# A change to a kernel

A Trainium2 kernel in Tile. Each change is traced through the code before it is run; then its result is given, and at the end why.

## The inputs

From the reference program:

~~~python
D_MODEL = 1024
BATCH = 1
SEQ = 256
DEPTH = 4
HEAD_DIM = 64
ROT_DIM = HEAD_DIM // 4
ROPE_THETA = 500000.0
N_MIXERS = 3
A_HEADS = D_MODEL // HEAD_DIM
A_KV_HEADS = 4
A_WINDOW = 128
WIN_BLK = 128
B_HEADS = D_MODEL // HEAD_DIM
B_GROUPS = ((128, 1), (512, 4), (2048, 16))
C_HEADS = D_MODEL // HEAD_DIM
MOBA_BLOCK = 256
MOBA_TOPK = 3
MOBA_QCHUNK = 16
D_FF = ((8 * D_MODEL + 3 * 256 - 1) // (3 * 256)) * 256
DN_ALPHA = (2 * DEPTH) ** 0.25
DN_BETA = (8 * DEPTH) ** -0.25
LN_EPS = 1e-5
NEG = -1e30
DEPTH_2 = 2
MEM_TOKENS = 256
N_BRANCH = 4
BRANCH_DIM = 512
CONV_DIM = 512
CONV_WIDTH = 3
DSA_HEADS = 8
DSA_HEAD_DIM = 64
IDX_HEADS = 8
IDX_DIM = 64
TOPK_MAX = 256
Q_BLOCK = 128
HG_HEADS = 4
HG_DK = 128
HG_DV = 128
HG_CHUNK = 64
MEM_HEADS = 4
MEM_HEAD_DIM = 128
ROT_DIM_2 = DSA_HEAD_DIM // 4
FFN_DIM = ((8 * D_MODEL // 3 + 255) // 256) * 256
EPS = 1e-6
IN_COLS = sum(SPLIT_SIZES)
_drawn_inputs = setup_inputs
def setup_inputs(seed=0):
    out = dict(first_inputs(seed))
    for name, value in second_inputs(seed + 1).items():
        if name != "x":
            out[name + "_2"] = value
    return out
def setup_inputs(seed=0):
    import zlib
    import numpy as np
    out = dict(_drawn_inputs(seed))
    spreads = {}
    factors = {'a_b_qkv': 2.876,
     'a_sinks': 5.562,
     'dsa_q_norm_2': 8.0,
     'dsa_k_norm_2': 8.0,
     'hgrn_lower_bounds_2': 4.111,
     'hgrn_out_norm_2': 5.581,
     'mem_norm_2': 8.0,
     'mem_q_norm_2': 8.0,
     'mem_k_norm_2': 8.0,
     'norm_ffn_2': 2.752}
    for name, (base, spread) in spreads.items():
        noise = np.random.default_rng([zlib.crc32(name.encode()), seed]).standard_normal(out[name].shape)
        drawn = base * np.exp(spread * noise) if base else spread * noise
        out[name] = __import__('jax').numpy.asarray(drawn.astype(out[name].dtype))
    for name, factor in factors.items():
        out[name] = (out[name] * factor).astype(out[name].dtype)
    return out
~~~

## The kernel

This version passes the check below. Parts that the changes do not touch are left out, as marked.

~~~python
import heapq
from contextlib import ExitStack
import numpy as np
import concourse.bass as bass
import concourse.tile as tile
from concourse import bacc, bass_utils, mybir
F32 = mybir.dt.float32
F32R = mybir.dt.float32r
I32 = mybir.dt.int32
AF = mybir.ActivationFunctionType
ALU = mybir.AluOpType
AX = mybir.AxisListType
P = 128
S = 256
D = 1024
NT = S // P
KT = D // P
HD = 64
DFF = 2816
DEPTH = 4
DEPTH_2 = 2
ALPHA = float((2 * DEPTH) ** 0.25)
LN_EPS = 1e-5
EPS = 1e-6
NEG = -1e30
RAW = 4
WSP = 8
SLACK = 150.0
PELAT = 200.0
SB = 217
PV = 135
LAGS = {"a": 4, "bc": 3, "out": 5, "ffn": 2, "end": 6, "in": 5, "out2": 3}
ENDCH = 4
HOT = "iq"
ORD = ("idx", "iq", "dq", "mq", "cx", "cc", "cb")
BC = 2
LOW = 0
LNS = ("bn", "bn")
AUTO = -200.0
OCT = 1
QUADS = 2
SCA = 600.0
SCN = 2
PTN = 2
MM = 3
XT = 8
PATIENCE = 3000.0
ONLY0 = False
STOCK = 4
SLOTS = 14
class Event:
    def __init__(self, flow):
        self.flow, self.time, self.waiters = flow, None, []
    def set(self, time=None):
        self.time = self.flow.cur if time is None else time
        for g in self.waiters:
            self.flow.at(self.time, g)
        self.waiters = []
class Buf:
    def __init__(self, slots, t):
        self.slots, self.t, self.also = slots, t, None
    def __getitem__(self, k):
        return self.t[k]
    def free(self, time=None):
        f = self.slots.flow
        f.at(f.cur if time is None else time, lambda: self.slots.release(self.t))
        if self.also:
            self.also.free(time)
class Slots:
    def __init__(self, flow, n, make, back=None):
        self.flow, self.n, self.make, self.back, self.waiters = flow, n, make, back, []
    def want(self, *args):
        return (self, args)
    def two(self, *args):
        return (self, (2, args))
    def take(self, args):
        if args and args[0] == 2:
            return [self.take(args[1]) for _ in range(2)] if self.n > 1 else None
        if self.n > 0:
            self.n -= 1
            return Buf(self, self.make(*args))
    def release(self, t):
        if self.back:
            self.back(t)
        self.n += 1
        while self.waiters:
            got = self.take(self.waiters[0][1])
            if got is None:
                break
            self.flow.resume(self.waiters.pop(0)[0], got)
class Flow:
    LAT = 250.0
    def __init__(self):
        self.now = self.cur = 0.0
        self.heap, self.asks, self.seq = [], [], 0
        self.busy = dict(act=0.0, dve=0.0, pool=0.0, dma=0.0)
        self.table = None
        self.idle = {"act": [], "dve": []}
        self.cold, self.spans = True, []
        self.urgent = self.stock = self.lag = 0
        self.soon, self.limit = False, 4
    def at(self, time, what):
        self.seq += 1
        heapq.heappush(self.heap, (time, self.seq, what))
    def spawn(self, gen):
        self.at(self.cur, gen)
    def resume(self, gen, value=None):
        try:
            while True:
# ... lines 110 to 130 left out
                else:
                    slots, args = got
                    if not slots.waiters:
                        value = slots.take(args)
                        if value is not None:
                            continue
                    slots.waiters.append((gen, args))
                return
        except StopIteration:
            pass
    def rank(self, ask):
        r = ask[0]
        if r == (5, 0) and self.lag > self.limit:
            r = (6, 0)
        elif r[0] == 5 and r[1] >= NT and self.soon:
            r = (4, r[1])
        return r, ask[1]
# ... lines 148 to 178 left out
    def op(self, eng, ns):
        end = max(self.busy[eng], self.cur) + ns
        self.busy[eng] = end
        return end + self.LAT
    def act(self, n, table=None):
        ns = n / 1.2 + 120
        if table is not None and table != self.table:
            self.table = table
            ns += 1300
        return self.op("act", ns)
    def dve(self, n):
        return self.op("dve", n / 0.96 + 75)
    def pool(self, n):
        return self.op("pool", n * 2.1 + 120)
    def pe(self, ns):
        while self.spans and self.spans[0][1] < self.now - 3413:
            self.spans.pop(0)
        share = sum(b - max(a, self.now - 3413) for a, b in self.spans) / 3413
        self.cold = share < 0.97 if self.cold else share < 0.35
        if self.cold:
            ns *= 2
        if self.spans and self.spans[-1][1] == self.now:
            self.spans[-1][1] += ns
        else:
            self.spans.append([self.now, self.now + ns])
        self.now += ns
        self.cur = self.now
        return self.now + PELAT
class Parts:
    def __init__(self, h, l, evs=(), levs=()):
        self.h, self.l, self.evs, self.levs = h, l, evs, levs
    def free(self):
        self.h.free()
        self.l.free()
class Piece:
    def __init__(self, flow, srcs):
        self.srcs, self.hready, self.ready, self.users = srcs, Event(flow), Event(flow), NT
        self.buf = None
    def used(self, t):
        f = self.ready.flow
        if self.users == NT:
            f.stock -= 1
        if t < NT:
            f.lag += 1 - 2 * t
        self.users -= 1
        if self.users == 0:
            self.buf.free()
class Net:
    def __init__(self, nc, tc, ctx, t_in, out):
# ... lines 228 to 230 left out
        pool = lambda name, bufs=1, **kw: ctx.enter_context(tc.tile_pool(name=name, bufs=bufs, **kw))
        self.const = pool("const")
        sb, ps = pool("work"), pool("psum", space=bass.MemoryType.PSUM)
        def slots(tag, n, p=sb):
            return Slots(f, n, lambda shape, dt=F32: p.tile(shape, dt, tag=tag, name=self.nm(tag), bufs=n))
        self.raw = slots("raw", RAW)
        wh, wl = slots("wh", WSP), slots("wl", WSP)
        self.wsp = Slots(f, WSP, lambda shape: (wh.make(shape, F32R), wl.make(shape, F32R)))
        self.xs = slots("x", 4)
        self.xT = slots("xT", XT)
        self.bc = slots("bc", BC)
        self.s = slots("s", SLOTS)
        self.sc = self.pieces("sc", SCN)
        self.pT = self.pieces("pT", PTN)
        self.mm = slots("mm", MM, ps)
        self.acc = slots("acc", 8 - MM, ps)
        self.sm = pool("small", 4)
        self.lead = Slots(f, MM - 1, lambda: None)
        self.turns = Slots(f, 2, lambda _: None)
        self.octets = Slots(f, OCT, lambda _: None)
        self.quads = Slots(f, QUADS, lambda _: None)
        self.plan, self.groups, self.rows = [], {}, {}
    def pieces(self, tag, n):
        buf = self.const.tile([P, n * 1560], F32, name=tag)
        def cut(w):
            left = [buf[:, k * w:(k + 1) * w] for k in range(n * 1560 // w)]
            return Slots(self.f, len(left), lambda: left.pop(0), left.append)
        return {w: cut(w) for w in (520, 1560)}
    def room(self, slots, n):
        return slots[520 if n <= 256 else 1560].want()
    def halves(self, sc, n):
        w = 260 if n <= 256 else 780
        return [sc[:, z * w:(z + 1) * w] for z in range(2)]
    def nm(self, s):
        self.n += 1
        return f"{s}_{self.n}"
    def small(self, shape, tag):
        return self.sm.tile(shape, F32, tag=tag, name=self.nm(tag))
    def event(self):
        return Event(self.f)
    def group(self, key, w, *ranges, rows=256):
        g = [Piece(self.f, [w[k:k + rows, a:b].rearrange("(k p) c -> p k c", p=P) for a, b in ranges])
             for k in range(0, w.shape[0], rows)]
        assert key not in self.groups
        self.groups[key] = g
        self.plan += g
    def loader(self):
        nc = self.nc
        for piece in self.plan:
            shape = [P, piece.srcs[0].shape[1], sum(s.shape[2] for s in piece.srcs)]
            raw = yield self.raw.want(shape)
            at = 0
            for src in piece.srcs:
                nc.sync.dma_start(raw[:, :, at:at + src.shape[2]], src)
                at += src.shape[2]
            self.f.spawn(self.split(piece, raw, shape, self.f.op("dma", shape[1] * shape[2] * 1.45) + 1800))
    def split(self, piece, raw, shape, arrival):
        nc, f = self.nc, self.f
        yield arrival
        piece.buf = yield self.wsp.want(shape)
        h, l = piece.buf.t
        yield "act", 1
        nc.scalar.copy(h[:], raw[:])
        end = f.act(shape[1] * shape[2])
        piece.hready.set(end)
        yield end
        yield "dve", 1
        nc.vector.tensor_sub(l[:], raw[:], h[:])
        end = f.dve(shape[1] * shape[2])
        raw.free(end)
        piece.ready.set(end)
        f.stock += 1
    def dense(self, t, xt, key, ps):
        nc, f = self.nc, self.f
        n, pieces = ps.shape[-1], self.groups[key]
        last = 2 * len(pieces) - 1
        left, todo = [3] * len(pieces), [3] * (last + 1)
        waiting, there = [], lambda ev: ev is None or ev.time is not None and ev.time <= f.cur
        count = 0
        def product(a, b, j, k):
            nonlocal count
            count += 1
            nc.tensor.matmul(ps, a[:, k, :], b[:, k % 2, :], start=count == 1, stop=count == 3 * (last + 1))
            f.pe(max(n, 384) / 2.4 + 2.5)
            todo[k] -= 1
            if todo[2 * j] == todo[2 * j + 1] == 0:
                pieces[j].used(t)
        def flush():
            for w in [w for w in waiting if there(w[0])]:
                waiting.remove(w)
                product(*w[1:])
        for j, piece in enumerate(pieces):
            yield piece.hready
            h, l = piece.buf.t
            for k in (2 * j, 2 * j + 1):
                part = lambda evs: evs[k * len(evs) // (last + 1)] if evs else None
                if xt.evs:
                    yield part(xt.evs)
                if len(waiting) > 7:
                    yield waiting[0][0]
                yield "pe", (5, t)
                flush()
                product(xt.h, h, j, k)
                waiting += [(piece.ready, xt.h, l, j, k), (part(xt.levs), xt.l, h, j, k)]
                flush()
        while waiting:
# ... lines 337 to 340 left out
    def phase(self, t, name):
        if t == 0:
            self.f.limit = LAGS[name]
    def proj(self, t, xt, key, n=512):
        lead = None if t == NT - 1 else (yield self.lead.want())
        ps = yield self.mm.want([P, 512])
        ps.also = lead
        end = yield from self.dense(t, xt, key, ps[:, :n])
        return ps, end
    def turn(self, blocks, rank):
        nc = self.nc
        ps = yield self.acc.want([P, 512])
        yield "pe", rank
        for j, b in enumerate(blocks):
            nc.tensor.transpose(ps[:, j * P:(j + 1) * P], b, self.ident[:])
        yield self.f.pe(112 * len(blocks))
        return ps
    def turned(self, blocks, dst, rank):
        n = len(blocks)
        ps = yield from self.turn(blocks, rank)
        p3 = ps[:, :n * P].rearrange("p (j t) -> p j t", j=n)
        busy = self.f.busy
        if max(busy["act"], self.f.cur) < max(busy["dve"], self.f.cur) + AUTO:
            self.nc.scalar.copy(dst, p3)
            end = self.f.act(n * P)
        else:
            self.nc.vector.tensor_copy(dst, p3)
            end = self.f.dve(n * P)
        ps.free(end)
        yield end
    def parts(self, h, l, blocks, rank, hev=None, lev=None):
        n = len(blocks)
        ps = yield from self.turn(blocks, rank)
# ... lines 374 to 385 left out
    def hurry(self, n, t):
        if not ONLY0 or t == 0:
            self.f.urgent += n
    def pair(self, n):
        h = yield self.xT.want([P, KT, P], F32R)
        l = yield self.xT.want([P, KT, P], F32R)
        return Parts(h, l, *([self.event() for _ in range(n)] for _ in range(2)))
    def parts_x(self, x, rank, hurried=False, late=0.0, then=None):
        xt = yield from self.pair(2)
        self.f.spawn(self.parts_2(xt, x, rank, hurried, late, then))
        return xt
    def parts_2(self, xt, x, rank, hurried, late, then):
        for g in range(2):
            yield late * g
            k = slice(4 * g, 4 * g + 4)
            yield from self.parts(xt.h[:, k, :], xt.l[:, k, :],
                                  [x[:, (4 * g + j) * P:(4 * g + j + 1) * P] for j in range(4)], rank,
                                  xt.evs[g], xt.levs[g])
        if hurried:
            self.hurry(-1, rank[1])
        if then:
            then()
    def add_row(self, key, row, n=D):
        self.rows[key] = [self.event(), row, n]
    def load_rows(self):
        for r in self.rows.values():
            b = yield self.bc.want([P, D])
            self.nc.sync.dma_start(b[:, :r[2]], r[1].partition_broadcast(P))
            r.append(b)
            r[0].set(self.f.op("dma", 1500.0) + 2000)
    def row(self, *key):
        r = self.rows[key]
        yield r[0]
        return r[3]
    def setup(self):
# ... lines 421 to 438 left out
        V = nc.vector
# ... lines 440 to 476 left out
    def rotate(self, q, nh, tab):
        eng = self.nc.vector
        a = self.sm.tile([P, 8, 16], F32, tag="ra", name=self.nm("ra"), bufs=2)
        b = self.sm.tile([P, 8, 16], F32, tag="rb", name=self.nm("rb"), bufs=2)
        a, b = a[:, :nh, :], b[:, :nh, :]
        c = tab[:, 0].rearrange("p a e -> p (a e)")[:, None, :].to_broadcast([P, nh, 16])
        eng.tensor_tensor(a, q[:, :, 0:16], c, op=ALU.mult)
        eng.tensor_tensor(b[:, :, 0:8], q[:, :, 8:16], tab[:, 1, 0][:, None, :].to_broadcast([P, nh, 8]), op=ALU.mult)
        eng.tensor_tensor(b[:, :, 8:16], q[:, :, 0:8], tab[:, 1, 1][:, None, :].to_broadcast([P, nh, 8]), op=ALU.mult)
        eng.tensor_tensor(q[:, :, 0:16], a, b, op=ALU.add)
        self.f.dve(nh * 16)
        self.f.dve(nh * 8)
        self.f.dve(nh * 8)
        return self.f.dve(nh * 16) + 300
    def heads(self, t, two, l, m, left):
        nc, f = self.nc, self.f
        nb = len(two[0][2])
        n = nb * P
        sc = yield self.room(self.sc, n)
        scs = self.halves(sc, n)
        w = n
        if two[0][5] is not None:
            w = n + 1
            for head, s in zip(two, scs):
                nc.gpsimd.tensor_copy(s[:, n:w], head[5])
        at = 0
        ends = [0.0, 0.0]
        for j in range(len(two[0][1])):
            both = [head[1][j] for head in two]
            wb = len(both[0][0]) * P
            pss = yield self.acc.two([P, 512])
            yield "pe", (1, t)
            for b in range(len(both[0][0])):
                for head, (ks, _), ps in zip(two, both, pss):
                    g, k = ks[b]
                    nc.tensor.matmul(ps[:, b * P:(b + 1) * P], head[0][g], k, start=True, stop=True)
            yield f.pe(2 * SB * len(both[0][0]))
            for z, (head, (ks, mask), ps, s) in enumerate(zip(two, both, pss, scs)):
                mz = m[:, z:z + 1]
                src, dst = ps[:, :wb], s[:, at:at + wb]
                if len(mask.shape) == 3:
                    src, dst = (x.rearrange("p (g s) -> p g s", g=mask.shape[1]) for x in (src, dst))
                nc.vector.tensor_tensor_reduce(dst, src, mask, -0.125, head[4] if j == 0 else mz,
                                               ALU.add, ALU.min, accum_out=mz)
                ends[z] = f.dve(wb + 40)
                ps.free(ends[z])
            at += wb
        for z, s in enumerate(scs):
            yield ends[z]
            nc.scalar.activation(s[:, :w], s[:, :w], AF.Exp, scale=-1.0, bias=m[:, z:z + 1], accum_out=l[:, z:z + 1])
            end = f.act(n + 220, "exp")
        yield end
        pT = yield from self.shares(t, sc, n, l)
        yield "pe", (1, t)
        for b in range(nb):
            for z, head in enumerate(two):
                nc.tensor.matmul(head[3], head[2][b], pT[:, (z * nb + b) * P:(z * nb + b + 1) * P],
                                 start=b == 0, stop=b == nb - 1)
        f.pe(2 * PV * nb)
        pT.free(f.now)
        self.through(left)
    def shares(self, t, sc, n, l):
        nc, f = self.nc, self.f
        nb = n // P
        scs = self.halves(sc, n)
        nc.vector.reciprocal(l, l)
        first = f.dve(8)
        ends = []
        for z, s in enumerate(scs):
            if max(f.busy["act"], first) < f.busy["dve"] + SCA:
                nc.scalar.mul(s[:, :n], s[:, :n], l[:, z:z + 1])
                ends.append(f.act(n))
            else:
                nc.vector.tensor_scalar(s[:, :n], s[:, :n], l[:, z:z + 1], None, op0=ALU.mult)
                ends.append(f.dve(n))
        pT = yield self.room(self.pT, n)
        blocks = [(s[:, b * P:(b + 1) * P], end) for s, end in zip(scs, ends) for b in range(nb)]
        evs = []
        for g in range(0, 2 * nb, 4):
            some = blocks[g:g + 4]
            yield max(end for _, end in some)
            ev = self.event()
            evs.append(ev)
            f.spawn(self.then(self.turned([b for b, _ in some],
                                          pT[:, g * P:(g + len(some)) * P].rearrange("p (j t) -> p j t", t=P),
                                          (1, t)), ev))
        for ev in evs:
            yield ev
        sc.free()
        return pT
    def through(self, left):
        left[0] -= 1
        if left[0] == 0:
            left[1].set(self.f.now + 260)
    def by_two(self, t, heads, l, m, left):
        for h in range(0, len(heads), 2):
            self.f.spawn(self.heads(t, heads[h:h + 2], l[:, h:h + 2], m[:, h:h + 2], left))
    def weights_a(self, i, j):
        w = self.i["a_w_qkv"][j]
        self.group((i, "kv"), w, (D, D + 512))
        for c in range(2):
            self.group((i, "q", c), w, (c * 512, c * 512 + 512))
    def shared_a(self, i, j):
        sh = dict(kT=[None] * NT, v=[None] * NT, kv=[self.event() for _ in range(NT)], left=[NT])
        nc = self.nc
        sh.update(nsink=self.sinks[:, 1, j])
        return sh
    def mixer_a(self, i, j, t, xt, sh):
        nc, f = self.nc, self.f
        ps, end = yield from self.proj(t, xt, (i, "kv"))
        f.spawn(self.kv_a(t, i, ps, end, sh))
        qT = [None] * 2
        qe = [self.event() for _ in range(2)]
        for c in range(2):
            ps, end = yield from self.proj(t, xt, (i, "q", c))
# ... lines 592 to 603 left out
    def after_a(self, sh, evs):
        for ev in evs:
            yield ev
        sh["left"][0] -= 1
        if sh["left"][0] == 0:
            for z in sh["kT"] + sh["v"]:
                z.free()
# ... lines 611 to 633 left out
    def q_a(self, t, i, c, ps, end, sh, qT, ev):
# ... lines 635 to 640 left out
        ps.free(end)
        if t == NT - 1 and c == 1:
            b.free(end)
        yield self.roped
        yield self.rotate(q[:], 8, self.rope[1][t])
        qT[c] = yield self.s.want([P, 4, P])
        yield from self.turned([q[:, 2 * h:2 * h + 2, :].rearrange("p a d -> p (a d)") for h in range(4)],
                               qT[c][:], (1, t))
        q.free()
        ev.set()
    def octet_a(self, t, c, qT, sh, m, l, oT, done):
        nc, f = self.nc, self.f
        turn = yield self.octets.want(None)
        ops = yield self.acc.want([P, 512])
        left = [4, self.event()]
        ts = range(t + 1)
        heads = []
        for hh in range(8):
            h = 8 * c + hh
            r = slice((hh % 2) * HD, (hh % 2) * HD + HD)
            g = h // 4
            heads.append(([qT[c][r, hh // 2, :]],
                          [([(0, sh["kT"][u][r, g, :]) for u in ts], self.masks[:, 0, (1 - t) * P:])],
                          [sh["v"][u][:, g, :] for u in ts], ops[r, (hh // 2) * P:(hh // 2 + 1) * P],
                          sh["nsink"][:, h:h + 1], sh["nsink"][:, h:h + 1]))
        self.by_two(t, heads, l[:, 8 * c:8 * c + 8], m[:, 8 * c:8 * c + 8], left)
        yield left[1]
        turn.free()
        qT[c].free()
        yield from self.finish_heads(ops, 4, oT, 4 * c, done, oT.levs[c])
    def finish_heads(self, ops, nb, oT, k0, hev, lev):
        nc, f = self.nc, self.f
        p3 = ops[:, :nb * P].rearrange("p (j t) -> p j t", j=nb)
        h, l = oT.h[:, k0:k0 + nb, :], oT.l[:, k0:k0 + nb, :]
        nc.scalar.copy(h, p3)
        end = f.act(nb * P)
        if hev:
            hev.set(end)
        yield end
        nc.vector.tensor_sub(l, p3, h)
        end = f.dve(nb * P)
        ops.free(end)
        lev.set(end)
    def weights_bc(self, i, w, ng):
        for qd in range(4):
            for g in range(ng):
                if qd % 2 == 0:
                    c0 = (3 * g + 2) * D + qd * 256
                    self.group((i, "v", qd, g), w, (c0, c0 + 512))
                self.group((i, "qk", qd, g), w, *[((3 * g + z) * D + qd * 256, (3 * g + z) * D + (qd + 1) * 256)
                                                  for z in range(2)])
    def shared_bc(self, ng):
        e = lambda: [[self.event() for _ in range(NT)] for _ in range(4)]
        return dict(v={}, qk={}, ready=e(), count=[[0] * NT for _ in range(4)], heads=[0] * 4)
    def mixer_bc(self, i, mask_ids, t, xt, sh):
        nc, f = self.nc, self.f
        ng = len(mask_ids)
        tab = self.rope[1][t]
        oT = yield from self.pair(4)
# ... lines 700 to 710 left out
    def arrived(self, t, qd, sh):
        sh["count"][qd][t] -= 1
        if sh["count"][qd][t] == 0:
            sh["ready"][qd][t].set()
    def v_bc(self, t, qd, g, ps, end, sh):
        nc, f = self.nc, self.f
        yield end
        v = yield self.s.want([P, 8, HD])
        nc.scalar.copy(v[:].rearrange("p h d -> p (h d)"), ps[:])
        end = f.act(512)
        ps.free(end)
        yield end
        sh["v"][qd // 2, g, t] = v
        self.arrived(t, qd, sh)
# ... lines 725 to 738 left out
    def quad(self, t, qd, mask_ids, sh, oT):
        nc, f = self.nc, self.f
        ng = len(mask_ids)
        for u in range(t + 1):
            yield sh["ready"][qd][u]
            if qd % 2:
                yield sh["ready"][qd - 1][u]
        if qd:
            yield oT.evs[qd - 1]
        m = self.small([P, 4], "m4")
        l = self.small([P, 4], "l4")
        turn = yield self.quads.want(None)
        ops = yield self.acc.want([P, 512])
        left = [2, self.event()]
        ts = range(t + 1)
        if t == 0:
            split = [range(ng)]
        else:
            split = [range(g, min(g + 2, ng)) for g in range(0, ng, 2)]
        heads = []
        for hh in range(4):
            r = slice((hh % 2) * HD, (hh % 2) * HD + HD)
            banks = []
            for gs in split:
                a, b = mask_ids[gs[0]], mask_ids[gs[-1]] + 1
                mask = self.masks[:, a:b, P:] if t == 0 else self.masks[:, a:b, :].rearrange("p g s -> p (g s)")
                if t == 0 and ng == 1:
                    mask = self.masks[:, a, P:]
                banks.append(([(g, sh["qk"][qd, g, u][r, 2 + hh // 2, :]) for g in gs for u in ts], mask))
            heads.append(([sh["qk"][qd, g, t][r, hh // 2, :] for g in range(ng)], banks,
                          [sh["v"][qd // 2, g, u][:, 4 * (qd % 2) + hh, :] for g in range(ng) for u in ts],
                          ops[r, (hh // 2) * P:(hh // 2 + 1) * P], -NEG, None))
        self.by_two(t, heads, l[:], m[:], left)
        yield left[1]
        turn.free()
        sh["heads"][qd] += 1
        if sh["heads"][qd] == NT:
            for g in range(ng):
                for u in range(NT):
                    sh["qk"][qd, g, u].free()
                    if qd % 2:
                        sh["v"][qd // 2, g, u].free()
        yield from self.finish_heads(ops, 2, oT, 2 * qd, oT.evs[qd], oT.levs[qd])
    def stats(self, kind):
        return kind, self.small([P, 2, 6], "bst") if kind == "bn" else self.small([P, 4], "sums")
    def square(self, out, src, acc, bias=0.0):
        self.nc.scalar.activation(out, src, AF.Square, scale=1.0 / 32, bias=bias, accum_out=acc)
        return self.f.act(out.shape[-1] + 220)
    def norm(self, t, r, old, gb, st):
# ... lines 788 to 797 left out
        else:
# ... lines 799 to 803 left out
            old.free(end)
        halves = [slice(0, 512), slice(512, 1024)]
        def center():
            for hs in halves:
                if t:
                    yield "dve", 0
                nc.vector.scalar_tensor_tensor(r[:, hs], r[:, hs], mv[:, 0:1], g[:, hs],
                                               op0=ALU.subtract, op1=ALU.mult)
                f.dve(580)
# ... lines 813 to 818 left out
        yield pw
        for hs in halves:
            if t:
                yield "dve", 0
# ... lines 823 to 827 left out
        kind, acc = st or ("", None)
# ... lines 829 to 864 left out
    def gains(self, i, which):
        g = yield from self.row(i, "g", which)
        b = yield from self.row(i, "b", which)
        return g, b
    def done_gains(self, t, gb):
        if t == NT - 1:
            for z in gb:
                z.free(self.f.busy["dve"])
    def then(self, gen, ev):
        ev.set((yield from gen))
    def weights_ffn(self, i, wu, wd):
        up = lambda ch: self.group((i, "g", ch), wu, (ch * 512, ch * 512 + 512)) or \
            self.group((i, "u", ch), wu, (DFF + ch * 512, DFF + ch * 512 + 512))
        down = lambda ch: self.group((i, "d", ch), wd[ch * 512:min(ch * 512 + 512, DFF), :], (0, D), rows=P)
        up(0)
        for ch in range(1, 5):
            up(ch)
            down(ch - 1)
        self.group((i, "g", 5), wu, (5 * 512, DFF), (DFF + 5 * 512, 2 * DFF))
        down(4)
        down(5)
# ... lines 886 to 888 left out
        acc = []
# ... lines 890 to 907 left out
    def silu(self, t, n, g, end, ev, keep=False):
        nc, f = self.nc, self.f
        yield end
        b = yield self.s.want([P, 512])
        nc.scalar.activation(b[:, :n], g[:, :n], AF.Silu)
        end = f.act(n, "silu")
        if not keep:
            g.free(end)
        ev.append(b)
        ev[0].set(end)
# ... lines 918 to 933 left out
    def down(self, t, i, ch, hid, acc):
# ... lines 935 to 942 left out
        ends = []
# ... lines 944 to 960 left out
        return acc, ends
    def add_norm(self, t, i, acc, ends, sh):
        f = self.f
        r = yield self.xs.want([P, D])
# ... lines 965 to 1039 left out
    def prescale(self, t, i, xt):
        bo = yield from self.row(i, "bo")
        yield xt.evs[1]
        yield "dve", 2
        x = self.x[t]
        self.nc.vector.scalar_tensor_tensor(x[:], x[:], ALPHA, bo[:], op0=ALU.mult, op1=ALU.add)
        end = self.f.dve(1100)
        if t == NT - 1:
            bo.free(end)
# ... lines 1049 to 1054 left out
        self.seg1, self.ends = (self.masks[:, k:k + 2, :].rearrange("p a s -> p (a s)") for k in (2, 4))
# ... lines 1056 to 1071 left out
    def starter(self, t, end):
        yield end
        self.f.spawn(self.tokens(t))
    def setup2(self):
        nc, f = self.nc, self.f
        self.causal = self.const.tile([P, P], I32, name="causal")
        nc.sync.dma_start(self.causal[:], self.i["c_causal"])
        c = lambda shape, name: self.const.tile(shape, F32, name=name)
# ... lines 1080 to 1087 left out
        ps = yield self.acc.want([P, 512])
# ... lines 1089 to 1109 left out
        self.at = c([P, 4, P], "at")
# ... lines 1111 to 1131 left out
    def weights_lift(self, li, n):
        for c in range(2):
            g0 = 5320 + n * D + c * 512
            self.group((("h", li), "gate", n, c), self.i["w_in_2"][li], (g0, g0 + 512))
            self.group((("h", li), "lift", n, c), self.i["w_lift_2"][li, n], (c * 512, c * 512 + 512))
    def root(self, ss, n):
        self.nc.gpsimd.tensor_tensor(ss, ss, self.mhalf[:, :n], op=ALU.pow)
        return self.f.pool(60 + n)
    def rms_rows(self, x, st, g, y=None):
# ... lines 1141 to 1161 left out
        return y
    def rms_heads(self, out, ps, nh, hd, g):
        nc, f = self.nc, self.f
        ps3 = ps.rearrange("p (h d) -> p h d", d=hd)
# ... lines 1166 to 1179 left out
    def early(self, li):
        if li >= DEPTH_2:
            return
        e = lambda: [self.event() for _ in range(NT)]
        sh = self.sh["h", li] = dict(mk=[None] * NT, mkr=e(), mv=[None] * NT, mvr=e())
        sh["gmk"] = self.const.tile([P, P], F32, tag="gmk", name=self.nm("gmk"), bufs=2)
        self.nc.sync.dma_start(sh["gmk"][:], self.i["mem_k_norm_2"][li].partition_broadcast(P))
        mt, ready = [None] * NT, e()
        self.f.soon = False
        for u in range(NT):
            self.f.spawn(self.memory(u, li, sh, mt, ready[u]))
        self.f.spawn(self.memory_kv(li, sh, mt, ready))
    def shared_hybrid(self, li):
        nc = self.nc
        sh = self.sh["h", li]
        e = lambda: [self.event() for _ in range(NT)]
        sh.update(kk=[None] * NT, idx=e(), sel=[None] * NT, selr=e(), u=[None] * NT, ur=e(),
                  state=e(), hg=e(), y={(n, t): self.event() for n in range(4) for t in range(NT)}, yt={},
                  lifted={(n, t): self.event() for n in range(4) for t in range(NT)}, left=dict(kk=NT, mem=NT))
        gains = self.const.tile([P, 384], F32, tag="gains", name=self.nm("gains"))
        sh["gq"], sh["gk"], sh["gmq"], sh["go"] = (
            gains[:, a:b] for a, b in ((0, 64), (64, 128), (128, 256), (256, 384)))
        for k, nme in (("gq", "dsa_q_norm"), ("gk", "dsa_k_norm"), ("gmq", "mem_q_norm"), ("go", "hgrn_out_norm")):
            nc.sync.dma_start(sh[k], self.i[nme + "_2"][li].partition_broadcast(P))
# ... lines 1204 to 1263 left out
        acc, ends = yield from self.ffn(t, key, ft)
# ... lines 1265 to 1304 left out
    def select(self, t, ps, end, sh):
# ... lines 1306 to 1322 left out
        for h in range(0, 8, 2):
# ... lines 1324 to 1327 left out
            for u in range(t + 1):
                for z in range(2):
                    r = slice(z * HD, z * HD + HD)
                    nc.tensor.matmul(pss[z][:, u * P:(u + 1) * P], iq[r, h // 2, :], sh["kk"][u][1][r, :],
                                     start=True, stop=True)
            end = f.pe(2 * SB * (t + 1))
            for z in range(2):
                f.spawn(self.score(t, h + z, n, pss[z], end, rels[z], sum_, iw, rel if z else None))
        iq.free()
        yield f.now + 2500
        nc.vector.tensor_add(score, sum_, self.masks[:, 1, (1 - t) * P:])
        f.dve(n)
        cur = score
        for _ in range(8):
# ... lines 1342 to 1352 left out
        sh["selr"][t].set()
    def score(self, t, h, n, ps, end, rel, sum_, iw, piece):
        nc, f = self.nc, self.f
        yield end
# ... lines 1357 to 1364 left out
        end = f.dve(n + 66)
        if piece:
            piece.free(end)
    def sparse(self, t, ps, end, sh):
        nc, f = self.nc, self.f
# ... lines 1370 to 1376 left out
        q.free()
        for u in range(t + 1):
            yield sh["idx"][u]
        yield sh["selr"][t]
        sel, b = sh["sel"][t]
        m = self.small([P, 8], "dm")
        l = self.small([P, 8], "dl")
        turn = yield self.turns.want(None)
        ops = yield self.acc.want([P, 512])
        left = [4, self.event()]
        ts = range(t + 1)
        heads = []
        for h in range(8):
            r = slice((h % 2) * HD, (h % 2) * HD + HD)
            heads.append(([qT[r, h // 2, :]], [([(0, sh["kk"][u][0][r, :]) for u in ts], sel)],
                          [sh["kk"][u][2] for u in ts], ops[r, (h // 2) * P:(h // 2 + 1) * P], -NEG, None))
        self.by_two(t, heads, l[:], m[:], left)
        yield left[1]
        turn.free()
        qT.free()
        b.free()
        sh["left"]["kk"] -= 1
        if sh["left"]["kk"] == 0:
            for u in range(NT):
                sh["kk"][u][4].free()
        yield from self.branch(t, 1, ops, sh)
    ORDER = (3, 0, 1, 2)
    def y_tile(self, t, n, sh):
        k = self.ORDER.index(n)
        if k >= 2:
            yield sh["lifted"][self.ORDER[k - 2], t]
        y = yield self.xT.want([P, KT, P], F32R)
        sh["yt"][n, t] = y
        return Parts(y[:, 0:4, :], y[:, 4:8, :])
    def branch(self, t, n, ops, sh):
        oT = yield from self.y_tile(t, n, sh)
        yield from self.finish_heads(ops, 4, oT, 0, None, sh["y"][n, t])
    def lift(self, t, li, n, ht, merged, sh, new=False):
        nc, f = self.nc, self.f
        for c in range(2):
            cs = slice(c * 512, (c + 1) * 512)
            ps, end = yield from self.proj(t, ht, (("h", li), "gate", n, c))
            ev = [self.event()]
            f.spawn(self.gate(ps, end, ev))
            yield sh["y"][n, t]
# ... lines 1422 to 1426 left out
    def gate(self, ps, end, ev):
        nc, f = self.nc, self.f
        yield end
        g = yield self.s.want([P, 512])
        nc.scalar.activation(g[:], ps[:], AF.Sigmoid)
        end = f.act(512, "sigmoid")
        ps.free(end)
        ev.append(g)
        ev[0].set(end)
    def merge(self, ps, end, ev, merged, cs, new):
# ... lines 1437 to 1439 left out
        g = ev[1]
        dst = merged[:, cs] if new else g[:]
        nc.vector.tensor_mul(dst, g[:], ps[:])
        end = f.dve(512)
        ps.free(end)
        if not new:
            yield end
            nc.gpsimd.tensor_tensor(merged[:, cs], merged[:, cs], g[:], op=ALU.add)
# ... lines 1448 to 1464 left out
    def memory_kv(self, li, sh, mt, ready):
        for ev in ready:
            yield ev
        for c in range(2):
            for u in range(NT):
                yield self.groups[("h", li), "mem", c][0].ready
                ps, end = yield from self.proj(NT + u, mt[u], (("h", li), "mem", c))
                self.f.spawn((self.memory_k, self.memory_v)[c](u, ps, end, sh))
                if c == 1:
                    mt[u].free()
    def memory_k(self, u, ps, end, sh):
        yield end
        k = yield self.s.want([P, 4, P])
        yield from self.rms_heads(k[:], ps[:], 4, P, sh["gmk"][:])
        ps.free()
        mk = yield self.s.want([P, 4, P])
        yield from self.turned([k[:, h, :] for h in range(4)], mk[:], (3, u))
        k.free()
        sh["mk"][u] = mk
        sh["mkr"][u].set()
    def memory_v(self, u, ps, end, sh):
        yield end
        v = yield self.s.want([P, 4, P])
        self.nc.scalar.copy(v[:].rearrange("p h d -> p (h d)"), ps[:])
        end = self.f.act(512)
        ps.free(end)
        sh["mv"][u] = v
        sh["mvr"][u].set(end)
    def recall(self, t, ps, end, sh):
# ... lines 1494 to 1507 left out
        ops = yield self.acc.want([P, 512])
        left = [2, self.event()]
        for h in range(0, 4, 2):
            f.spawn(self.recall_two(t, h, qT, sh, ops, l[:, h:h + 2], m[:, h:h + 2], left))
# ... lines 1512 to 1519 left out
    def recall_two(self, t, h0, qT, sh, ops, l, m, left):
        nc, f = self.nc, self.f
        scale = float(P ** -0.5)
        rank = (1, t)
        sc = yield self.room(self.sc, S)
        ps = yield self.acc.want([P, 512])
        yield "pe", rank
        for z in range(2):
            for u in range(NT):
                nc.tensor.matmul(ps[:, (NT * z + u) * P:(NT * z + u + 1) * P], qT[:, h0 + z, :],
                                 sh["mk"][u][:, h0 + z, :], start=True, stop=True)
        yield f.pe(2 * SB * NT)
        nc.vector.tensor_reduce(m, ps[:].rearrange("p (z s) -> p z s", z=2), AX.X, ALU.max)
        f.dve(2 * S)
        nc.vector.tensor_scalar(m, m, -scale, None, op0=ALU.mult)
        yield f.dve(1)
        for z, s in enumerate(self.halves(sc, S)):
            nc.scalar.activation(s[:, :S], ps[:, z * S:(z + 1) * S], AF.Exp, scale=scale, bias=m[:, z:z + 1],
                                 accum_out=l[:, z:z + 1])
            end = f.act(S + 220, "exp")
        ps.free(end)
        yield end
        pT = yield from self.shares(t, sc, S, l)
        yield "pe", rank
        for z in range(2):
            h = h0 + z
            for b in range(NT):
                nc.tensor.matmul(ops[:, h * P:(h + 1) * P], sh["mv"][b][:, h, :],
                                 pT[:, (NT * z + b) * P:(NT * z + b + 1) * P], start=b == 0, stop=b == NT - 1)
        pT.free(f.pe(2 * SB * NT))
        self.through(left)
    def conv_u(self, t, ps, end, hold):
        nc, f = self.nc, self.f
        yield end
        a = yield self.s.want([P, 512])
        nc.scalar.copy(a[:], ps[:])
        end = f.act(512)
        ps.free(end)
        hold.append(a)
        hold[0].set(end)
# ... lines 1560 to 1598 left out
        ps = yield from self.turn([a[:, b * P:(b + 1) * P] for b in range(4)], (1, t))
# ... lines 1600 to 1616 left out
    def after(self, ev, buf):
        yield ev
        buf.free()
# ... lines 1620 to 1634 left out
        for src, dst in zip(sg, (f3, kT[:])):
# ... lines 1636 to 1655 left out
    def hg_i(self, t, li, ps, end, ev, sh):
        nc, f = self.nc, self.f
        yield end
        v = yield self.s.want([P, 4, P])
        nc.scalar.copy(v[:].rearrange("p h d -> p (h d)"), ps[:])
        end = f.act(512)
        ps.free(end)
        ev.append(v)
        ev[0].set(end)
    def hg_g(self, t, li, ps, end, ev, sh):
        nc, f = self.nc, self.f
        yield end
        g = yield self.s.want([P, 4, P])
        nc.scalar.activation(g[:].rearrange("p h d -> p (h d)"), ps[:], AF.Silu)
        end = f.act(512, "silu")
        ps.free(end)
        yield end
        nc.gpsimd.tensor_tensor(g[:], g[:], sh["go"][:, None, :].to_broadcast([P, 4, P]), op=ALU.mult)
        ev.append(g)
        ev[0].set(f.pool(512))
    def hgrn(self, t, li, ev, sh):
        nc, f = self.nc, self.f
        V = nc.vector
        def mul(o, a, b, n=256):
            V.tensor_tensor(o, a, b, op=ALU.mult)
            f.dve(n)
        yield ev["f"][0]
        _, fT, kT = ev["f"]
# ... lines 1684 to 1714 left out
        one = lambda z, half: z[:, :, half, 31:32].to_broadcast([P, 8, 32])
# ... lines 1716 to 1720 left out
        ks = inv[:].rearrange("p (h t) -> p h t", h=4)
        ps = yield self.acc.want([P, 512])
# ... lines 1723 to 1738 left out
        at = self.at
# ... lines 1740 to 1803 left out
    def run(self):
        self.weights()
        self.sh, self.st, self.finished = {}, [None] * NT, 0
        f = self.f
        f.spawn(self.load_x())
        f.run()
        assert self.finished == NT
INV = np.array([
# ... lines 1812 to 1816 left out
def mask_table():
    q = np.arange(P)[:, None] + P
    k = np.arange(S)[None, :]
    d = q - k
    ok = [(d >= 0) & (d <= 127), d >= 0, (d >= 0) & (d <= 128),
          (d >= 0) & (d % 4 == 0), (d >= 0) & (d % 16 == 0)]
    return np.where(np.stack(ok), 0.0, NEG).astype(np.float32)
def causal_blocks():
    s, t = np.arange(P)[:, None], np.arange(P)[None, :]
    return ((s // 64 == t // 64) & (t >= s)).astype(np.int32)
def kernel(**a):
# ... lines 1828 to 1833 left out
    t_in = {k: nc.dram_tensor(k, list(v.shape), mybir.dt.from_np(v.dtype), kind="ExternalInput").ap()
            for k, v in arrays.items()}
    out = nc.dram_tensor("out", [1, S, D], F32, kind="ExternalOutput").ap()
# ... lines 1837 to 1842 left out
~~~

## The check

Each version is built for the chip and then run in the instruction-level simulator with its race detector on. The run must end, and the outputs must be finite and agree with the reference within bounds. A version can fail by a data race, a semaphore race, a deadlock, NaN or inf, wrong values, a read of memory that it has not written, or a refusal by the build. The simulator fills memory that was never written with NaN and refuses most reads of bytes that still belong to an earlier tile. Tile gives a tile its slot at its first write; tiles of one tag take their slots in the order in which the code first writes them, while other ready work may be reordered; a deadlock over slots is found when the kernel is built.

## Change 1, to the kernel above

~~~diff
--- before.py
+++ after.py
@@ -37,7 +37,7 @@
 LOW = 0
 LNS = ("bn", "bn")
 AUTO = -200.0
-OCT = 1
+OCT = 2
 QUADS = 2
 SCA = 600.0
 SCN = 2
@@ -261,6 +261,10 @@
     def halves(self, sc, n):
         w = 260 if n <= 256 else 780
         return [sc[:, z * w:(z + 1) * w] for z in range(2)]
+    def several(self, slots, n, k):
+        if k == 2 or n <= P:
+            return [(yield self.room(slots, n))]
+        return (yield slots[520].two())
     def nm(self, s):
         self.n += 1
         return f"{s}_{self.n}"
@@ -488,57 +492,69 @@
         self.f.dve(nh * 8)
         self.f.dve(nh * 8)
         return self.f.dve(nh * 16) + 300
-    def heads(self, t, two, l, m, left):
-        nc, f = self.nc, self.f
-        nb = len(two[0][2])
+    def heads(self, t, some, l, m, left):
+        nc, f = self.nc, self.f
+        nh, nb = len(some), len(some[0][2])
         n = nb * P
-        sc = yield self.room(self.sc, n)
-        scs = self.halves(sc, n)
+        sc = yield from self.several(self.sc, n, nh)
+        if nh == 4 and nb == 1:
+            scs = [sc[0][:, z * 130:(z + 1) * 130] for z in range(nh)]
+        else:
+            scs = [x for piece in sc for x in self.halves(piece, n)]
         w = n
-        if two[0][5] is not None:
+        if some[0][5] is not None:
             w = n + 1
-            for head, s in zip(two, scs):
+            for head, s in zip(some, scs):
                 nc.gpsimd.tensor_copy(s[:, n:w], head[5])
         at = 0
-        ends = [0.0, 0.0]
-        for j in range(len(two[0][1])):
-            both = [head[1][j] for head in two]
-            wb = len(both[0][0]) * P
-            pss = yield self.acc.two([P, 512])
+        ends = [0.0] * nh
+        for j in range(len(some[0][1])):
+            of_all = [head[1][j] for head in some]
+            wb = len(of_all[0][0]) * P
+            per = 512 // wb if nh == 4 else 1
+            if nh // per == 1:
+                banks = [(yield self.acc.want([P, 512]))]
+            else:
+                banks = yield self.acc.two([P, 512])
+            pss = [banks[z // per][:, (z % per) * wb:(z % per + 1) * wb] for z in range(nh)]
             yield "pe", (1, t)
-            for b in range(len(both[0][0])):
-                for head, (ks, _), ps in zip(two, both, pss):
-                    g, k = ks[b]
-                    nc.tensor.matmul(ps[:, b * P:(b + 1) * P], head[0][g], k, start=True, stop=True)
-            yield f.pe(2 * SB * len(both[0][0]))
-            for z, (head, (ks, mask), ps, s) in enumerate(zip(two, both, pss, scs)):
+            for z in range(0, nh, 2):
+                for b in range(len(of_all[0][0])):
+                    for head, (ks, _), ps in list(zip(some, of_all, pss))[z:z + 2]:
+                        g, k = ks[b]
+                        nc.tensor.matmul(ps[:, b * P:(b + 1) * P], head[0][g], k, start=True, stop=True)
+            yield f.pe(nh * SB * len(of_all[0][0]))
+            for z, (head, (ks, mask), ps, s) in enumerate(zip(some, of_all, pss, scs)):
                 mz = m[:, z:z + 1]
-                src, dst = ps[:, :wb], s[:, at:at + wb]
+                src, dst = ps, s[:, at:at + wb]
                 if len(mask.shape) == 3:
                     src, dst = (x.rearrange("p (g s) -> p g s", g=mask.shape[1]) for x in (src, dst))
                 nc.vector.tensor_tensor_reduce(dst, src, mask, -0.125, head[4] if j == 0 else mz,
                                                ALU.add, ALU.min, accum_out=mz)
                 ends[z] = f.dve(wb + 40)
-                ps.free(ends[z])
+                if z % per == per - 1:
+                    banks[z // per].free(ends[z])
             at += wb
         for z, s in enumerate(scs):
             yield ends[z]
             nc.scalar.activation(s[:, :w], s[:, :w], AF.Exp, scale=-1.0, bias=m[:, z:z + 1], accum_out=l[:, z:z + 1])
             end = f.act(n + 220, "exp")
         yield end
-        pT = yield from self.shares(t, sc, n, l)
+        pTs = yield from self.shares(t, sc, scs, n, l)
         yield "pe", (1, t)
-        for b in range(nb):
-            for z, head in enumerate(two):
-                nc.tensor.matmul(head[3], head[2][b], pT[:, (z * nb + b) * P:(z * nb + b + 1) * P],
-                                 start=b == 0, stop=b == nb - 1)
-        f.pe(2 * PV * nb)
-        pT.free(f.now)
+        for z0 in range(0, nh, 2):
+            for b in range(nb):
+                for z in (z0, z0 + 1):
+                    head, q = some[z], z * nb + b
+                    pT = pTs[q // 4][:, q % 4 * P:(q % 4 + 1) * P] if len(pTs) > 1 else pTs[0][:, q * P:(q + 1) * P]
+                    nc.tensor.matmul(head[3], head[2][b], pT, start=b == 0, stop=b == nb - 1)
+        f.pe(nh * PV * nb)
+        for pT in pTs:
+            pT.free(f.now)
         self.through(left)
-    def shares(self, t, sc, n, l):
-        nc, f = self.nc, self.f
-        nb = n // P
-        scs = self.halves(sc, n)
+    def shares(self, t, sc, scs, n, l):
+        nc, f = self.nc, self.f
+        nb, nh = n // P, len(scs)
         nc.vector.reciprocal(l, l)
         first = f.dve(8)
         ends = []
@@ -549,28 +565,33 @@
             else:
                 nc.vector.tensor_scalar(s[:, :n], s[:, :n], l[:, z:z + 1], None, op0=ALU.mult)
                 ends.append(f.dve(n))
-        pT = yield self.room(self.pT, n)
+        pTs = yield from self.several(self.pT, n, nh)
         blocks = [(s[:, b * P:(b + 1) * P], end) for s, end in zip(scs, ends) for b in range(nb)]
         evs = []
-        for g in range(0, 2 * nb, 4):
+        for g in range(0, nh * nb, 4):
             some = blocks[g:g + 4]
             yield max(end for _, end in some)
             ev = self.event()
             evs.append(ev)
+            pT, at = (pTs[g // 4], 0) if len(pTs) > 1 else (pTs[0], g)
             f.spawn(self.then(self.turned([b for b, _ in some],
-                                          pT[:, g * P:(g + len(some)) * P].rearrange("p (j t) -> p j t", t=P),
+                                          pT[:, at * P:(at + len(some)) * P].rearrange("p (j t) -> p j t", t=P),
                                           (1, t)), ev))
         for ev in evs:
             yield ev
-        sc.free()
-        return pT
+        for z in sc:
+            z.free()
+        return pTs
     def through(self, left):
         left[0] -= 1
         if left[0] == 0:
             left[1].set(self.f.now + 260)
-    def by_two(self, t, heads, l, m, left):
-        for h in range(0, len(heads), 2):
-            self.f.spawn(self.heads(t, heads[h:h + 2], l[:, h:h + 2], m[:, h:h + 2], left))
+    def by_some(self, t, heads, l, m):
+        k = 4 if len(heads[0][2]) <= 2 else 2
+        left = [len(heads) // k, self.event()]
+        for h in range(0, len(heads), k):
+            self.f.spawn(self.heads(t, heads[h:h + k], l[:, h:h + k], m[:, h:h + k], left))
+        return left[1]
     def weights_a(self, i, j):
         w = self.i["a_w_qkv"][j]
         self.group((i, "kv"), w, (D, D + 512))
@@ -652,7 +673,6 @@
         nc, f = self.nc, self.f
         turn = yield self.octets.want(None)
         ops = yield self.acc.want([P, 512])
-        left = [4, self.event()]
         ts = range(t + 1)
         heads = []
         for hh in range(8):
@@ -663,8 +683,7 @@
                           [([(0, sh["kT"][u][r, g, :]) for u in ts], self.masks[:, 0, (1 - t) * P:])],
                           [sh["v"][u][:, g, :] for u in ts], ops[r, (hh // 2) * P:(hh // 2 + 1) * P],
                           sh["nsink"][:, h:h + 1], sh["nsink"][:, h:h + 1]))
-        self.by_two(t, heads, l[:, 8 * c:8 * c + 8], m[:, 8 * c:8 * c + 8], left)
-        yield left[1]
+        yield self.by_some(t, heads, l[:, 8 * c:8 * c + 8], m[:, 8 * c:8 * c + 8])
         turn.free()
         qT[c].free()
         yield from self.finish_heads(ops, 4, oT, 4 * c, done, oT.levs[c])
@@ -749,7 +768,6 @@
         l = self.small([P, 4], "l4")
         turn = yield self.quads.want(None)
         ops = yield self.acc.want([P, 512])
-        left = [2, self.event()]
         ts = range(t + 1)
         if t == 0:
             split = [range(ng)]
@@ -768,8 +786,7 @@
             heads.append(([sh["qk"][qd, g, t][r, hh // 2, :] for g in range(ng)], banks,
                           [sh["v"][qd // 2, g, u][:, 4 * (qd % 2) + hh, :] for g in range(ng) for u in ts],
                           ops[r, (hh // 2) * P:(hh // 2 + 1) * P], -NEG, None))
-        self.by_two(t, heads, l[:], m[:], left)
-        yield left[1]
+        yield self.by_some(t, heads, l[:], m[:])
         turn.free()
         sh["heads"][qd] += 1
         if sh["heads"][qd] == NT:
@@ -1383,15 +1400,13 @@
         l = self.small([P, 8], "dl")
         turn = yield self.turns.want(None)
         ops = yield self.acc.want([P, 512])
-        left = [4, self.event()]
         ts = range(t + 1)
         heads = []
         for h in range(8):
             r = slice((h % 2) * HD, (h % 2) * HD + HD)
             heads.append(([qT[r, h // 2, :]], [([(0, sh["kk"][u][0][r, :]) for u in ts], sel)],
                           [sh["kk"][u][2] for u in ts], ops[r, (h // 2) * P:(h // 2 + 1) * P], -NEG, None))
-        self.by_two(t, heads, l[:], m[:], left)
-        yield left[1]
+        yield self.by_some(t, heads, l[:], m[:])
         turn.free()
         qT.free()
         b.free()
@@ -1539,7 +1554,7 @@
             end = f.act(S + 220, "exp")
         ps.free(end)
         yield end
-        pT = yield from self.shares(t, sc, S, l)
+        pT, = yield from self.shares(t, [sc], self.halves(sc, S), S, l)
         yield "pe", rank
         for z in range(2):
             h = h0 + z
~~~

### Trace

1. The hunks, in order.
- `OCT` 1 to 2: two `octet_a` may run at once, each holding one `acc` PSUM tile.
- New `several`: one piece when `k == 2 or n <= P`, otherwise two 520-column pieces of `sc` or `pT`.
- `heads`: handles `nh` = 2 or 4 heads; new `scs` cuts of width 130; `per`, `banks` and `pss` map heads to `acc` banks; score matmuls, bank frees and the `pT` index are rewritten.
- `shares`: takes the lists `sc` and `scs`, returns the list `pTs`.
- `by_two` becomes `by_some` with `k = 4` when a head has at most 2 value blocks.
- `octet_a`, `quad`, `sparse`: call `by_some`; `left` moves inside it.
- `recall_two`: calls the new `shares` and unpacks one piece.

2. Which calls get `nh == 4`? `len(heads[0][2])` is `t + 1` in `octet_a` and `sparse`, so 1 or 2, and `k = 4` always. In `quad` it is `ng * (t + 1)`: for `ng = 1` it is 1 or 2, `k = 4`; for `ng = 3` it is 3 or 6, `k = 2`. With `k = 2`, `per = 1`, `nh // per = 2`, `acc.two` is taken and `pss[z] = banks[z][:, 0:wb]`, one bank per head. That path keeps its old mapping.

3. The bank mapping for `nh == 4`, from `per = 512 // wb` and `pss = [banks[z // per][:, (z % per) * wb:(z % per + 1) * wb] ...]`.
- `t = 0`: `wb = 128`, `per = 4`, one bank. Heads 0, 1, 2, 3 write columns 0:128, 128:256, 256:384, 384:512 of the same tile.
- `t = 1`: `wb = 256`, `per = 2`, two banks. Heads 0 and 1 share `banks[0]` (0:256, 256:512); heads 2 and 3 share `banks[1]`.
All slices lie inside 512 columns. A `[P, 512]` fp32 tile is 2 KiB a partition, exactly one bank.

4. Which rows of the array does each head use? In `octet_a`, `r = slice((hh % 2) * HD, (hh % 2) * HD + HD)`, the stationary operand is `qT[c][r, hh // 2, :]` and the moving one `sh["kT"][u][r, g, :]`. Even heads contract over partitions 0:64, odd heads over 64:128. The Trainium skill, "TensorE: Matmul & The Clock Gate", states that the row position of a tile follows the operands' start partition and that matmuls on distinct row groups run concurrently, starting a few nanoseconds apart. Even and odd heads are therefore different row tiles. Each output is `[128, 128]`, so it covers all four quadrants of its bank.

5. The score matmuls by hand, `for z in range(0, nh, 2)`, then `b`, then the pair `[z:z + 2]`.
- `t = 0`, `octet_a`, first group: head 0 (rows 0:64) to columns 0:128; head 1 (rows 64:128) to 128:256; head 2 (rows 0:64) to 256:384; head 3 (rows 64:128) to 384:512. Four consecutive matmuls, one bank, alternating row tile.
- `t = 1`: head 0 to `banks[0]` 0:128, head 1 to `banks[0]` 256:384, head 0 to 128:256, head 1 to 384:512; then heads 2 and 3 likewise in `banks[1]`, the last trip being head 3, `b = 1`, columns 384:512.

6. Does anything keep two such neighbours apart? They write disjoint columns and read `qT` and `kT` only, so no data dependency joins them. Tile orders same-bank accesses of two different engines; two TensorE instructions get queue order only. Queue order fixes start and end order, and by step 4 it does not prevent overlap across row tiles. No instruction, wait or manual dependency stands between the matmuls in the loop; `yield f.pe(...)` comes after it and is only the planner's clock. The Trainium skill, "PSUM — Partial Sum Buffer", states that different row tiles cannot access one bank at the same time, that software must synchronise them, and that two such writes into one bank and quadrant raised the collision error from 4 fp32 columns up. These write 128 columns. Before the change `pss = yield self.acc.two([P, 512])` gave the even and odd head separate banks, which was the separation; the new `banks[z // per]` removes it. This is a PSUM bank conflict, present in every `nh == 4` call.

7. Do the written-bits suffer? Every score matmul has `start=True, stop=True`; it clears bits over the bank, not data, and nothing accumulates there, so earlier columns keep their values. The value matmuls keep, per pair `z0`, the order `b` outer, `z` inner. They contract over 128 partitions of `v` and `pT`, and the even and odd head write `ops[r, ...]` in different quadrants. Pair `z0 = 0` ends with `stop` before pair `z0 = 2` issues its `start`, so no open group is cleared.

8. SBUF cuts. For `nb == 1`, four cuts of 130 fill the 520 piece; with the sink `w = 129 <= 130`, and column 128 is written by `nc.gpsimd.tensor_copy(s[:, n:w], head[5])` before the `Exp` reads it. For `nb == 2`, two pieces give four halves of 260, `w = 257`. `pT` for `t = 0`: one piece, `q` = 0..3, columns up to 512. For `t = 1`: `g` = 0, 4 write `pTs[0]`, `pTs[1]` at 0:512; reads use `q = z * 2 + b` = 0..7 at `pTs[q // 4]`, column block `q % 4`, matching the order of `blocks`. For `nh = 2`, `nb = 6`, one 1560 piece holds 12 blocks, 1536 columns. `recall_two` has `k == 2`, so `pT,` unpacks a single piece.

9. Frees. `z % per == per - 1` frees the single bank after head 3's reduce for `per = 4`, and the banks after heads 1 and 3 for `per = 2`. Each bank's reduces are all issued before its free. `left` is 2 for eight heads and 1 for four.

10. Can `OCT = 2` starve the slots? `acc` has `8 - MM = 5` tiles. Two octets hold 2 as `ops`; 3 remain. `heads` takes one or two together and frees them after the reduces without asking for more; `turn` takes one and frees it after the copy. Each holder releases unaided, so that cycle does not close. There are 3120 / 520 = 6 pieces of `sc` and of `pT`; `pT` is taken while `sc` is held, and a `pT` holder needs only `acc`. Other `acc` holders in `ffn` are left out. `Slots.take` tests `args[0] == 2`; `two()` passes `(2, ())`, and the inner `take(())` calls `make()` correctly.

11. Weighing. Steps 7 to 9 close; step 10 finds no cycle in the printed lines, so a slot deadlock remains only a lesser possibility. The fault of step 6 does not depend on the planner's schedule: the neighbouring matmuls of heads 0 and 1 always share a bank from row positions 0 and 64, with no wait between them. It is met in the first `octet_a` of layer 0, before any output is compared. The forecast is a PSUM bank conflict between two TensorE writes; a refusal of the same pattern at build is the runner-up.

Verdict before the run: it fails with a data race (chance of passing: 12 in 100).

### Result

The version failed with a data race.

~~~text
PsumBankConflict: PSUM bank conflict (core 0): PE WRITE(acc_91_454) and the earlier PE WRITE(acc_91_454) both use PSUM bank 4, partitions 0-31, and nothing orders them: the earlier instruction is PE instruction #159 and engine PE is only synchronized with PE instructions through #134. PSUM collision: two Tensor Engine matmuls from different row tiles (stationary operands at SBUF partitions 0 and 64, tiling mode 64x128) write the same PSUM bank quadrant (partitions 0-127 and 0-127) without ordering. The PE array runs different row tiles of one tiling mode concurrently; on trn2 this is NRT error 1004 (PSUM_COLLISION) at 4 or more fp32 columns per matmul and silently wrong sums at 1-2 columns.
Prior Instruction I-460 :  PE Matmult wait:S[Activation_49]>=19 out=[dt.float32@acc_91_454_set:[[512, 128], [1, 128]]] in=[dt.float32@s_52_309_set:[[512, 64], [1, 128]], dt.float32@s_72_386_set:[[512, 64], [1, 128]]] start_tensor_calc=True stop_tensor_calc=True tile_size=(64, 128) tile_position=(0, 0) 
Current Instruction I-461 :  PE Matmult out=[dt.float32@acc_91_454_set+128:[[512, 128], [1, 128]]] in=[dt.float32@s_52_309_set+32768:[[512, 64], [1, 128]], dt.float32@s_72_386_set+32768:[[512, 64], [1, 128]]] start_tensor_calc=True stop_tensor_calc=True tile_size=(64, 128) tile_position=(64, 0) 
~~~

## Trying a fix

Step 6 found it: I-460 and I-461 are the scores of heads 0 and 1 at `t = 0`, row positions 0 and 64, columns 0 and 128 of `acc_91_454`. `z // per` set it off; a repair must bank heads by parity and free accordingly.

~~~diff
--- before.py
+++ after.py
@@ -512,10 +512,6 @@
             of_all = [head[1][j] for head in some]
             wb = len(of_all[0][0]) * P
-            per = 512 // wb if nh == 4 else 1
-            if nh // per == 1:
-                banks = [(yield self.acc.want([P, 512]))]
-            else:
-                banks = yield self.acc.two([P, 512])
-            pss = [banks[z // per][:, (z % per) * wb:(z % per + 1) * wb] for z in range(nh)]
+            banks = yield self.acc.two([P, 512])
+            pss = [banks[z % 2][:, (z // 2) * wb:(z // 2 + 1) * wb] for z in range(nh)]
             yield "pe", (1, t)
             for z in range(0, nh, 2):
@@ -533,6 +529,6 @@
                                                ALU.add, ALU.min, accum_out=mz)
                 ends[z] = f.dve(wb + 40)
-                if z % per == per - 1:
-                    banks[z // per].free(ends[z])
+                if z >= nh - 2:
+                    banks[z % 2].free(ends[z])
             at += wb
         for z, s in enumerate(scs):
~~~

Even heads now share one bank at rows 0:64 and odd heads the other at rows 64:128, so each score bank sees one row tile. Columns end at 2 * 256 = 512, and each bank is freed after its last reduce. The new risk is `acc`: two `ops` leave 3 of 5 tiles and every group takes 2; a further two held in left-out code could starve it. That, or a hidden fault, weighs less than the cure. Chance of passing: 83 in 100.

The patched version passed the check.

The run confirms that banking by parity removes the conflict and that the `acc` tiles suffice with `OCT = 2`; the left-out holders feared in the forecast did not starve it. The patched version was not run on a chip. The patch cures the fault. It gives up the single shared bank at `t = 0`: a group of four heads now takes two `acc` tiles. The forecast's "must" is too strong: a wait between the two row tiles would also keep the rule. Among the printed lines, `select` scores each parity into `pss[z]`; the lines that make `pss` are left out, so only the passing check speaks for it.

## Why change 1 failed

The rule comes from the message and the Trainium skill, "PSUM — Partial Sum Buffer", which agree: different row tiles may not write one bank quadrant at once unless software synchronises them; queue order does not. Before the change, `acc.two` with one bank per head protected these pairs. The repair picks the bank by the same parity that picks the row tile. A chip would meet this fault as error 1004, since these writes are far wider than the error's threshold.

The trace in hindsight. One slip is found, with no bearing on the fault: step 9's `left` of 1 for four heads holds only where `k = 4`; with `k = 2`, as in step 2's `quad` of `ng = 3`, `len(heads) // k` is 2. Steps 3 to 6 decided it. The run settles step 11's runner-up: the build accepted the pattern and the run reported it. Step 10's slot doubt rested on left-out holders in `ffn`; the failing version built without a slot deadlock, and the patched version passed with `OCT = 2` unchanged and two `acc` tiles for every group in `heads`. Step 2's `ng` values and step 11's "first `octet_a` of layer 0" rested on left-out lines; the message names no caller. The `t = 1` conflict of step 5 was not reported.

To carry over. When a change packs several matmul outputs into one PSUM bank, list the start partition of each matmul's operands: outputs from different row tiles (here 0 and 64) of one tiling mode that cover the same quadrants need separate banks, a wait or an explicit drain, even on disjoint columns.
